# A change to a kernel

A Trainium2 kernel in Tile. Each change is traced through the code before it is run; then its result is given, and at the end why.

## The inputs

From the reference program:

~~~python
D_MODEL = 1024
BATCH = 1
SEQ = 1024
DEPTH = 1
CHUNK = 64
EPS = 1e-6
SSM_WIDTH = 512
SSM_GROUP = 16
SSM_GROUPS = SSM_WIDTH // SSM_GROUP
SSM_STATE = 64
DT_MIN = 1e-3
DT_MAX = 1e-1
ATT_HEADS = 8
HEAD_DIM = 128
ATT_WIDTH = ATT_HEADS * HEAD_DIM
Q_BLOCK = 128
N_BRANCHES = 2
IN_SPLITS = (
    SSM_WIDTH,
    SSM_WIDTH + ATT_WIDTH,
    SSM_WIDTH + 2 * ATT_WIDTH,
    SSM_WIDTH + 3 * ATT_WIDTH,
    SSM_WIDTH + 3 * ATT_WIDTH + ATT_HEADS,
    SSM_WIDTH + 3 * ATT_WIDTH + ATT_HEADS + D_MODEL,
)
IN_COLS = SSM_WIDTH + 3 * ATT_WIDTH + ATT_HEADS + N_BRANCHES * D_MODEL
PEER_HEADS = 8
PEER_KEYS = 128
PEER_EXPERTS = PEER_KEYS * PEER_KEYS
PEER_QUERY = 256
PEER_HALF = PEER_QUERY // 2
PEER_TOPK = 16
TOKEN_BLOCK = 128
kernel_name = "hybrid_s5_fox_peer_block"
~~~

The reference program's inputs, by name, type and shape:

~~~text
x: float32 [1, 1024, 1024]
mix_norm_g: float32 [1, 1024]
w_in: float32 [1, 1024, 5640]
ssm_a_re: float32 [1, 32, 64]
ssm_a_im: float32 [1, 32, 64]
ssm_log_step: float32 [1, 32]
ssm_b_re: float32 [1, 32, 64, 16]
ssm_b_im: float32 [1, 32, 64, 16]
ssm_c_re: float32 [1, 32, 16, 64]
ssm_c_im: float32 [1, 32, 16, 64]
ssm_d: float32 [1, 512]
ssm_w_glu: float32 [1, 512, 2048]
fox_forget_bias: float32 [1, 8]
q_norm_g: float32 [1, 128]
k_norm_g: float32 [1, 128]
w_out: float32 [1, 1024, 1024]
ffn_norm_g: float32 [1, 1024]
peer_w_query: float32 [1, 1024, 2048]
peer_sub_keys: float32 [1, 8, 2, 128, 128]
peer_u: float32 [1, 16384, 1024]
peer_v: float32 [1, 16384, 1024]
~~~

## The kernel

This version passes the check below. Parts that the changes do not touch are left out, as marked.

~~~python
import math
from contextlib import ExitStack
import concourse.bass as bass
import concourse.tile as tile
from concourse import mybir
from concourse._compat import with_exitstack
import concourse._compat as _compat
def _warn_once_fixed(msg, *args, **kwargs):
    kwargs.pop("level", None)
    pass
_compat.warn_once_per_call_stack = _warn_once_fixed
_compat.log.warn_once_per_call_stack = _warn_once_fixed
try:
    import concourse.bass as _b
    _b.log.warn_once_per_call_stack = _warn_once_fixed
except Exception:
    pass
FT = mybir.dt.float32
FR = mybir.dt.float32r
BF = mybir.dt.bfloat16
I32 = mybir.dt.int32
U32 = mybir.dt.uint32
AF = mybir.ActivationFunctionType
OP = mybir.AluOpType
AX = mybir.AxisListType.X
S = 1024
D = 1024
P = 128
GROUPS = ((0, 512), (512, 512))
HALF = 1
DENSE = (1, 2, 3, 4, 5)
GATHERED = (0, 6, 7)
H = 8
L = 8
CH = 16
EPS = 1e-6
BESIDE = {"first": (0, 0), "att": (6, 2), "resp": (6, 2), "branch": (7, 3), "glu": (2, 2),
          "out": (5, 3), "norm": (3, 1), "mix": (3, 0)}
SETUP, SCAN = 2, 3
PUMP_ACT, PUMP_ROW = 2.5, 4.7
BATCH = 32
NCAND = 60
PASSES = ((0, 0), (0, 1), (1, 0))
def passes(n, late=0):
    first = [z for z in PASSES if not z[late]]
    return [(k, *z) for k in range(n) for z in first] + [(k, *z) for k in range(n) for z in PASSES if z[late]]
@with_exitstack
def kernel_body(ctx: ExitStack, tc: tile.TileContext, x, w_in, w_f, w_query, w_out, w_glu,
# ... lines 49 to 51 left out
    const = ctx.enter_context(tc.tile_pool(name="const", bufs=1))
    dram = ctx.enter_context(tc.tile_pool(name="dram", bufs=1, space=bass.MemoryType.DRAM))
    psum = ctx.enter_context(tc.tile_pool(name="psum", bufs=1, space=bass.MemoryType.PSUM))
    def mm_bank(shape, dtype=FT):
        return psum.tile(shape, dtype, name="mm", bufs=2)
    def tp_bank(shape, dtype=FT):
        return psum.tile(shape, dtype, name="tp", bufs=2)
    idf = const.tile([P, P], FT)
    idb = const.tile([P, P], BF)
    later = const.tile([P, P], BF)
    with tc.tile_pool(name="setup", bufs=1) as sp:
        jp = sp.tile([P, P], I32)
# ... lines 64 to 67 left out
    none = const.tile([4, P], BF)
    nc.vector.memset(none, 0.0)
    iota = const.tile([P, P], FT)
    nc.gpsimd.iota(iota, pattern=[[1, P]], base=0, channel_multiplier=0,
                   allow_small_or_imprecise_dtypes=True)
    iotb = const.tile([P, 16], BF)
    nc.vector.tensor_copy(iotb, iota[:, :16])
    def row_bcast(pool, name, src, n, parts=P):
        t = pool.tile([parts, n], FT, name=name)
        nc.sync.dma_start(t, bass.AP(tensor=src.tensor, offset=src.offset, ap=[[0, parts], [1, n]]))
        return t
    qg = const.tile([P, 1], FT)
    kg = const.tile([P, 1], FT)
    fb = const.tile([H, 1], FT)
    def load_constants():
        for t, src in ((qg, q_g), (kg, k_g), (fb, f_bias)):
            nc.sync.dma_start(t, src)
        nc.vector.tensor_scalar(qg, qg, float(P) ** -0.5, None, op0=OP.mult)
    cum_end = const.tile([H, 1], FT)
    nc.vector.memset(cum_end, 0.0)
    s_carry = const.tile([P, 2, 16], FT)
    nc.vector.memset(s_carry, 0.0)
    d_u = dram.tile([S, 512], FT, name="d_u")
    d_ck = dram.tile([H, 4, S], FT, name="d_ck")
    d_cq = dram.tile([H, 4, S], FT, name="d_cq")
    d_k = [dram.tile([P, 2, S], FT, name=f"d_k{h}") for h in range(H)]
    d_v = [dram.tile([P, S // P, 2, P], FT, name=f"d_v{h}") for h in range(H)]
    d_m = [dram.tile([P, H, n], FT, name=f"d_m{g}") for g, (_, n) in enumerate(GROUPS)]
    d_sm = dram.tile([P, 32, 256], FT, name="d_sm")
    d_t = [dram.tile([P, H, n], FT, name=f"d_t{g}") for g, (_, n) in enumerate(GROUPS)]
    d_s2 = dram.tile([P, 4, 8, P], FT, name="d_s2")
    d_uT = [dram.tile([P, 16, 2, n // L], FT, name=f"d_uT{g}") for g, (_, n) in enumerate(GROUPS)]
    d_X = [dram.tile([P, 2, n // L, 16], FT, name=f"d_X{g}") for g, (_, n) in enumerate(GROUPS)]
    d_sw = dram.tile([P, 16, 2, P], FT, name="d_sw")
    d_sc = [dram.tile([2, P, 16, P], FT, name=f"d_sc{n}") for n in range(2)]
    d_bb = dram.tile([2, P, 16, CH], FT, name="d_bb")
    d_x = [dram.tile([P, D], FT, name=f"d_x{b}") for b in range(S // P)]
    d_h = [dram.tile([P, D], FT, name=f"d_h{b}") for b in range(S // P)]
    N1 = DENSE[0] * P
    N2 = N1 + P
    d_hT = dram.tile([P, 8, 2, GROUPS[0][1] - N2], FT, name="d_hT")
    d_s = [dram.tile([P, 2, H, 2, 16], FT, name=f"d_s{b}") for b in range(S // P)]
    def rsqrt(pool, out_, m):
        t = pool.tile(list(m.shape), FT, name="rsq_t", bufs=2)
        nc.vector.tensor_scalar(out_.bitcast(I32), m.bitcast(I32), -0.5, 1597463007.0,
                                op0=OP.mult, op1=OP.add)
        for _ in range(3):
            nc.vector.scalar_tensor_tensor(t, out_, -0.5, out_, op0=OP.mult, op1=OP.mult)
            nc.vector.tensor_mul(t, t, m)
            nc.vector.scalar_tensor_tensor(out_, t, 1.5, out_, op0=OP.add, op1=OP.mult)
    def top16(v, best, at):
        for k in range(0, 16, 8):
            nc.vector.max(best[:, k:k + 8], v)
            nc.vector.max_index(at[:, k:k + 8], best[:, k:k + 8], v)
            if k == 0:
                nc.vector.match_replace(v, best[:, 0:8], v, -3.0e38)
    def transposed(dst, src):
        for half in range(2):
            pt = tp_bank([P, 4, P])
            for i in range(4):
                c = half * 4 + i
                nc.tensor.transpose(pt[:, i, :], src[:, c * P:(c + 1) * P], idf)
            hi = dst[:, half * 4:half * 4 + 4, 0, :]
            nc.scalar.activation(hi, pt, AF.Copy)
            nc.vector.tensor_sub(dst[:, half * 4:half * 4 + 4, 1, :], pt, hi)
    def stacked(dst, src, halves=slice(0, 2), groups=slice(0, 16)):
        for j, gh in enumerate(range(2)[halves]):
            for i in range(2):
                nc.sync.dma_start(dst[i * 64:(i + 1) * 64, j], src[i, gh * 64:(gh + 1) * 64, groups])
    def s5_setup():
        G2 = 16
        with tc.tile_pool(name="s5set", bufs=1, side="right") as sp:
            def load(name, src, shape):
                t = sp.tile(shape, FT, name=name)
                nc.sync.dma_start(t, src)
                return t
# ... lines 144 to 150 left out
            def small(name):
                return sp.tile([P, G2], FT, name=name)
            def ts(o, i, a, b=None, op0=OP.mult, op1=OP.add):
                if b is None:
                    nc.vector.tensor_scalar(o, i, a, None, op0=op0)
                else:
                    nc.vector.tensor_scalar(o, i, a, b, op0=op0, op1=op1)
            def stt(o, a, s, b, op0, op1):
                nc.vector.scalar_tensor_tensor(o, a, s, b, op0=op0, op1=op1)
            MAGIC = 12582912.0
            en, er, eq = small("en"), small("er"), small("eq")
            ei = sp.tile([P, G2], I32, name="ei")
# ... lines 163 to 218 left out
            lp = sp.tile([P, 2, 9, G2], FT, name="lp")
# ... lines 220 to 260 left out
            bbr, bbi = sp.tile(big, FT, name="bbr"), sp.tile(big, FT, name="bbi")
            tb = sp.tile(big, FT, name="tb")
# ... lines 263 to 270 left out
            def lam(part, lo, n):
                v = lp[:, part, lo:lo + n, :].rearrange("p n g -> p g n")
                return v[:, :, :, None].to_broadcast([P, G2, n, CH])
            def over(v, n):
                return v[:, :, None, :].to_broadcast([P, G2, n, CH])
            cor = sp.tile([P, G2, 9, CH], FT, name="cor")
            coi = sp.tile([P, G2, 9, CH], FT, name="coi")
            tc9 = sp.tile([P, G2, 9, CH], FT, name="tc9")
# ... lines 279 to 290 left out
            win = sp.tile([P, 2, G2, 8, CH], FT, name="win")
# ... lines 292 to 300 left out
            nc.vector.tensor_add(w1, w1, t8)
            yield
            for g0 in range(0, G2, 2):
                pt = tp_bank([P, 2, 2, P])
                for g in range(2):
                    for i in range(2):
                        nc.tensor.transpose(pt[:, g, i, :],
                                            win[:, i, g0 + g].rearrange("p n c -> p (n c)"), idf)
                wt = sp.tile([P, 2, 2, P], FT, name="wt", bufs=2)
                nc.scalar.activation(wt, pt, AF.Copy)
                nc.sync.dma_start(d_sw[:, g0:g0 + 2], wt)
                yield
            bb = sp.tile([P, 2, G2, CH], FT, name="bb")
            stacked(bb, d_bb)
            rep = sp.tile([P, 2, G2, 8, CH], FT, name="win")
            for gh in range(2):
                nc.vector.tensor_copy(rep[:, gh], over(bb[:, gh], 8))
            for g0 in range(0, 32, 4):
                gh, gg = divmod(g0, 16)
                co = sp.tile([P, 1, 4, P], FT, name="co", bufs=2)
                stacked(co, d_sc[0], slice(gh, gh + 1), slice(gg, gg + 4))
                pk = mm_bank([P, 4, P])
                for j in range(4):
                    nc.tensor.matmul(pk[:, j, :], rep[:, gh, gg + j].rearrange("p n c -> p (n c)"),
                                     co[:, 0, j, :], start=True, stop=True)
                kz = sp.tile([P, 4, 256], FT, name="kz", bufs=2)
                nc.vector.memset(kz[:, :, :P], 0.0)
                nc.scalar.activation(kz[:, :, P:], pk, AF.Copy)
                nc.sync.dma_start(d_sm[:, g0:g0 + 4], kz)
                yield
            o = d_sm[:, :, :]
            for j in range(32):
                nc.sync.dma_start(
                    d_s2[:, j // 8, j % 8, :].rearrange("(t h) m -> t h m", h=CH),
                    bass.AP(tensor=o.tensor, offset=o.offset + j * 256 + P,
                            ap=[[32 * 256 * CH - CH, 8], [32 * 256, CH], [1, P]]))
    lam_re = const.tile([P, 8, 2, 16], FT)
    lam_im = const.tile([P, 8, 2, 16], FT)
    pending, gating = [], []
    apart, apart_ctx = [], ExitStack()
    left = [0.0, 0.0]
    def pump(n, m=0):
        for i, (work, k) in enumerate(((pending, n), (gating, m))):
            left[i] += k
            while left[i] >= 1 and work:
                left[i] -= 1
                if next(work[0], True):
                    work.pop(0)
            if not work:
                left[i] = 0.0
    def front(g):
        t0, GT = GROUPS[g]
        NB, NC, B0 = GT // P, GT // L, t0 // P
        last_group = g + 1 == len(GROUPS)
        def hl_tile():
            return fe.tile([P, 8, 2, GT], FR, name="hT")
        def inverse_root(pool, o, m):
            nc.vector.tensor_scalar(m, m, 1.0 / D, EPS, op0=OP.mult, op1=OP.add)
            rsqrt(pool, o, m)
        def unit(src, part, kk=8):
            pump(*BESIDE[part])
            if g == 0 and part == "att":
                for _ in range(SETUP):
                    next(setup, None)
            parts = []
            for k0 in range(0, kk, 4):
                raw = fe.tile([P, 4, 256], FT, name="wraw", bufs=2)
                nc.sync.dma_start(raw, src[:, k0:k0 + 4, :])
                ws = fe.tile([P, 4, 2, 256], FR, name="ws", bufs=4)
                nc.scalar.activation(ws[:, :, 0, :], raw, AF.Copy)
                nc.vector.tensor_sub(ws[:, :, 1, :], raw, ws[:, :, 0, :])
                parts.append(ws)
            return parts
        def by_token(o, act, w, b, late=1):
            for n, (k, i, j) in enumerate(passes(8, late)):
                nc.tensor.matmul(o, act[:, k, i, b * P:(b + 1) * P], w[k // 4][:, k % 4, j, :],
                                 start=(n == 0), stop=(n == 23))
        def by_column(o, act, w, c, kk=8):
            for n, (k, i, j) in enumerate(passes(kk)):
                nc.tensor.matmul(o, w[k // 4][:, k % 4, i, c * P:(c + 1) * P], act[:, k, j, :],
                                 start=(n == 0), stop=(n == 3 * kk - 1))
        hT = hl_tile()
        with tc.tile_pool(name=f"nrm{g}", bufs=1, side="right", reuse_waits="tile") as sp:
            xs = []
            ms = sp.tile([P, NB], FT, name="ms")
            rs = sp.tile([P, NB], FT, name="rs")
            for b in range(NB):
                xb = sp.tile([P, D], FT, name="xb", bufs=NB)
                nc.sync.dma_start(xb, x[t0 + b * P:t0 + (b + 1) * P, :])
                sq = sp.tile([P, D], FT, name="sq", bufs=NB)
                nc.scalar.activation(sq, xb, AF.Square, accum_out=ms[:, b:b + 1])
                xs.append(xb)
            gmix = row_bcast(sp, "gmix", g_mix, D)
            if g == 0:
                load_constants()
            for b in range(NB):
                inverse_root(sp, rs[:, b:b + 1], ms[:, b:b + 1])
                hb = sp.tile([P, D], FT, name="sq", bufs=NB)
                nc.vector.scalar_tensor_tensor(hb, xs[b], rs[:, b:b + 1], gmix, op0=OP.mult, op1=OP.mult)
                transposed(hT[:, :, :, b * P:(b + 1) * P], hb)
        yield
        with tc.tile_pool(name=f"fg{g}", bufs=1, side="left", reuse_waits="tile") as sp:
            wf = sp.tile([P, 8, H], FT, name="wf")
            nc.sync.dma_start(wf, w_f)
            wfs = sp.tile([P, 8, 2, H], FR, name="wfs")
# ... lines 406 to 409 left out
            for k in range(8):
                for i, j in PASSES:
                    nc.tensor.matmul(pf, wfs[:, k, i, :], hT[:, k, j, :], start=(n == 0), stop=(n == 23))
                    n += 1
            lg = sp.tile([H, GT], FT, name="lg")
            nc.vector.tensor_scalar(lg, pf, fb, None, op0=OP.add)
            ab = sp.tile([H, GT], FT, name="ab")
# ... lines 417 to 420 left out
            ones = sp.tile([H, GT], FT, name="ones")
            nc.vector.memset(ones, 1.0)
            cum = sp.tile([H, GT], FT, name="cum")
            nc.vector.tensor_tensor_scan(cum, ones, lg, cum_end, op0=OP.mult, op1=OP.add)
            nc.vector.tensor_copy(cum_end, cum[:, GT - 1:GT])
            rows = sp.tile([H, 5, GT], FR, name="rows")
# ... lines 427 to 435 left out
        with tc.tile_pool(name=f"upr{g}", bufs=1, side="right", reuse_waits="tile") as sp:
            for c in range(2):
                w = unit(w_in[c], "first")
                for b in range(NB):
                    pp = mm_bank([P, 256])
                    by_token(pp, hT, w, b)
                    ut = sp.tile([P, 256], FT, name="ut", bufs=2)
                    nc.scalar.activation(ut, pp, AF.Copy)
                    nc.sync.dma_start(d_u[t0 + b * P:t0 + (b + 1) * P, c * 256:(c + 1) * 256], ut)
        HC = 2 * NC
        def load_chunks(pool):
            uc = pool.tile([HC, L, 256], FT, name="uc")
            for e in range(2):
                nc.sync.dma_start(uc[e * NC:(e + 1) * NC], d_u[t0:t0 + GT, e * 256:(e + 1) * 256]
                                  .rearrange("(c t) n -> c t n", t=L))
            return uc
        def scan():
            with tc.tile_pool(name=f"scan{g}", bufs=1, side="right", reuse_waits="tile") as ip:
                uc = load_chunks(ip)
                up = ip.tile([HC, 16, L, CH], FT, name="up")
                uT = ip.tile([P, 16, 2, NC], FT, name="uT")
                swt = []
                for k0 in range(0, 16, 8):
                    sw = ip.tile([P, 8, 2, P], FT, name="sw", bufs=2)
                    nc.sync.dma_start(sw, d_sw[:, k0:k0 + 8])
                    swt.append(sw)
                X = ip.tile([P, 2, NC + 1, 16], FT, name="X")
                nc.vector.tensor_copy(up, uc.rearrange("c t (q h) -> c q t h", q=16))
                for q0 in range(0, 16, 4):
                    pt = tp_bank([P, 4, 2, NC])
                    for q in range(4):
                        nc.tensor.transpose(pt[:, q].rearrange("p e c -> p (e c)"),
                                            up[:, q0 + q].rearrange("c t h -> c (t h)"), idf[:HC, :HC])
                    nc.scalar.activation(uT[:, q0:q0 + 4], pt, AF.Copy)
                nc.sync.dma_start(d_uT[g], uT)
                nc.vector.tensor_copy(X[:, :, 0], s_carry)
                for g0 in range(0, 16, 2):
                    pt = psum.tile([P, 2, 2, NC], FT, name="S", bufs=2)
                    for gg in range(2):
                        e, k = divmod(g0 + gg, 8)
                        for gh in range(2):
                            for i in range(2):
                                nc.tensor.matmul(pt[gh * 64:gh * 64 + 64, gg, i, :],
                                                 swt[e][:, k, i, gh * 64:gh * 64 + 64],
                                                 uT[:, 2 * k + gh, e, :], start=True, stop=True)
                    nc.scalar.activation(X[:, :, 1:, g0:g0 + 2].rearrange("p i c g -> p g i c"), pt, AF.Copy)
                shape = [P, 8, 2, 16]
                def advance(to, re, im, state, swapped):
                    t1 = ip.tile(shape, FT, name="t1", bufs=2)
                    t2 = ip.tile(shape, FT, name="t2", bufs=2)
                    nc.vector.tensor_mul(t1, re, state)
                    nc.vector.tensor_mul(t2, im, swapped)
                    nc.vector.tensor_add(to, to, t1)
                    nc.vector.tensor_add(to, to, t2)
# ... lines 490 to 504 left out
        sp = ap_ctx.enter_context(tc.tile_pool(name=f"att{g}", bufs=1, side="left", reuse_waits="tile"))
        pj = apart[0] if g else sp
        for hp in range(4):
# ... lines 508 to 512 left out
            ss = pj.tile([P, 2, NB, 2], FT, name="ss", bufs=2)
            rs = pj.tile([P, 2, NB, 2], FT, name="rs", bufs=2)
            for qk in range(2):
                w = unit(w_in[2 + 4 * qk + hp], "att")
                raw = pj.tile([P, NB, 2, P], FT, name="qkraw", bufs=2)
                for b in range(NB):
# ... lines 519 to 521 left out
                    for h in range(2):
                        sq = pj.tile([P, P], FT, name="sq")
                        nc.scalar.activation(sq, raw[:, b, h], AF.Square, accum_out=ss[:, qk, b, h:h + 1])
                raws.append(raw)
            nc.vector.tensor_scalar(ss, ss, 1.0 / P, EPS, op0=OP.mult, op1=OP.add)
            rsqrt(pj, rs, ss)
            qkT = []
            for qk, gv in ((0, qg), (1, kg)):
# ... lines 530 to 533 left out
                xT = sp.tile([P, 2, 2, GT], FR, name=("qT", "kT")[qk])
                for h in range(2):
                    pt = tp_bank([P, NB, P])
                    for b in range(NB):
                        nc.tensor.transpose(pt[:, b, :], raw[:, b, h, :], idf)
                    pt = pt.rearrange("p a b -> p (a b)")
                    nc.scalar.activation(xT[:, h, 0, :], pt, AF.Identity, scale=gv)
                    nc.vector.scalar_tensor_tensor(xT[:, h, 1, :], pt, gv, xT[:, h, 0, :],
                                                   op0=OP.mult, op1=OP.subtract)
                qkT.append(xT)
            qT, kT = qkT
            w = unit(w_in[10 + hp], "att")
            vs = sp.tile([P, 2, NB, 2, P], FR, name="vs")
            for b in range(NB):
# ... lines 548 to 550 left out
                nc.vector.tensor_sub(vs[:, :, b, 1, :], pp, vs[:, :, b, 0, :])
            if not last_group:
                for h in range(2):
                    nc.sync.dma_start(d_k[2 * hp + h][:, :, t0:t0 + GT], kT[:, h].bitcast(FT))
                    nc.sync.dma_start(d_v[2 * hp + h][:, B0:B0 + NB], vs[:, h].bitcast(FT))
            wg = unit(w_in[18 + hp], "att")
            for h in range(2):
                hd = 2 * hp + h
                n_keys = t0 + GT
                rk = sp.tile([4, S], FR, name="rk")
                nc.gpsimd.dma_start(rk[:, :n_keys], d_ck[hd, :, :n_keys])
                rq = sp.tile([4, GT], FR, name="rq")
                nc.gpsimd.dma_start(rq, d_cq[hd, :, t0:t0 + GT])
                keys = [(kT[:, h], t0)]
                if g:
                    kp = sp.tile([P, 2, t0], FR, name="kp")
                    nc.gpsimd.dma_start(kp, d_k[hd][:, :, :t0])
                    vp = sp.tile([P, B0, 2, P], FR, name="vp")
# ... lines 569 to 571 left out
                for b in range(NB):
                    ps = psum.tile([P, S], FT, name="S", bufs=2)
                    qs = slice(b * P, (b + 1) * P)
                    for kt, k0 in keys:
# ... lines 576 to 578 left out
                        for z, (i, j) in enumerate(PASSES):
                            nc.tensor.matmul(o, qT[:, h, i, qs], kt[:, j, :n], start=(z == 0), stop=False)
                        if last:
                            nc.tensor.matmul(o[:, n - P:n], idb, later, start=False, stop=False,
                                             skip_group_check=True)
                        nc.tensor.matmul(o, rq[:, qs], rk[:, k0:k0 + n], start=False, stop=True)
                    n = t0 + (b + 1) * P
                    nm = sp.tile([P, 1], FT, name="nm", bufs=4)
                    nc.vector.tensor_reduce(nm, ps[:, :n], axis=AX, op=OP.max, negate=True)
                    pr = sp.tile([P, n], FT, name=f"pr{b}")
                    sm = sp.tile([P, 1], FT, name="sm", bufs=4)
                    nc.scalar.activation(pr, ps[:, :n], AF.Exp, bias=nm, accum_out=sm)
                    ri = sp.tile([P, 1], FT, name="ri", bufs=4)
                    nc.vector.reciprocal(ri, sm)
                    nc.scalar.activation(pr, pr, AF.Copy, scale=ri)
                    probs.append(pr)
                pa = mm_bank([P, GT])
                by_column(pa, hT, wg, h)
                ta = sp.tile([P, GT], FT, name="ta")
                nc.scalar.activation(ta, pa, AF.Tanh, scale=0.5)
                po = psum.tile([P, GT], FT, name="S", bufs=2)
                for kb in range(B0 + NB):
                    b0 = max(0, kb - B0)
                    pt = tp_bank([P, NB, P])
                    for b in range(b0, NB):
                        nc.tensor.transpose(pt[:, b, :], probs[b][:, kb * P:(kb + 1) * P], idf)
                    pT = sp.tile([P, 2, GT], FR, name="pT", bufs=2)
                    qs = slice(b0 * P, GT)
# ... lines 607 to 610 left out
                    for z, (_, i, j) in enumerate(passes(1, 1)):
                        nc.tensor.matmul(po[:, qs], vt[:, i, :], pT[:, j, qs],
                                         start=(kb == 0 and z == 0), stop=False, skip_group_check=True)
                nc.tensor.matmul(po, none, none[:, None, :].to_broadcast([4, NB, P]), start=False, stop=True,
                                 skip_group_check=True)
                nc.scalar.activation(ta, ta, AF.Copy, bias=2.0, scale=2.0)
                nc.vector.tensor_mul(ta, ta, po)
                nc.sync.dma_start(d_m[g][:, hd, :], ta)
        ap_ctx.close()
        ap_ctx = ExitStack()
        sp = ap_ctx.enter_context(tc.tile_pool(name=f"ssm{g}", bufs=1, side="left", reuse_waits="tile"))
        dsk = sp.tile([HC, 256], FT, name="dsk")
        for e in range(2):
            nc.sync.dma_start(dsk[e * NC:(e + 1) * NC],
                              bass.AP(tensor=d_skip.tensor, offset=d_skip.offset + e * 256, ap=[[0, NC], [1, 256]]))
        uc = load_chunks(sp)
        nc.vector.tensor_mul(uc, uc, dsk[:, None, :].to_broadcast([HC, L, 256]))
        ip_ctx = ExitStack()
        ip = ip_ctx.enter_context(tc.tile_pool(name=f"resp{g}", bufs=1, side="left", reuse_waits="tile"))
        uT = ip.tile([P, 16, 2, NC], FT, name="uT")
        nc.sync.dma_start(uT, d_uT[g])
        X = ip.tile([P, 2, NC, 16], FT, name="X")
        stacked(X, d_X[g].rearrange("p i c g -> i p c g"), groups=slice(0, NC))
        for k0 in range(0, 8, 4):
            smt = ip.tile([P, 2, 2, 4, P], FT, name="sw", bufs=3)
            nc.sync.dma_start(smt.rearrange("p a b k m -> p (a b) k m"), d_s2[:, :, k0:k0 + 4, :])
            sct = ip.tile([P, 2, 2, 4, P], FT, name="sw", bufs=3)
            for e in range(2):
                stacked(sct[:, :, e], d_sc[1], groups=slice(8 * e + k0, 8 * e + k0 + 4))
            for gh in range(2):
                pump(*BESIDE["resp"])
                pt = mm_bank([P, 4, 2, NC])
                for k in range(4):
                    for e in range(2):
                        nc.tensor.matmul(pt[:, k, e, :], smt[:, gh, e, k, :], uT[:, 2 * (k0 + k) + gh, e, :],
                                         start=True, stop=False)
                        nc.tensor.matmul(pt[:, k, e, :], sct[:, gh, e, k, :], X[:, gh, :, 8 * e + k0 + k],
                                         start=False, stop=True)
                yg = ip.tile([P, 4, HC], FT, name="yg", bufs=2)
                nc.scalar.activation(yg, pt.rearrange("p k e c -> p k (e c)"), AF.Copy)
                pb = tp_bank([HC, 4, L, CH])
                for k in range(4):
                    nc.tensor.transpose(pb[:, k].rearrange("c t h -> c (t h)"), yg[:, k, :], idf)
                dst = uc.rearrange("c t (k b h) -> c t k b h", b=2, h=CH)[:, :, k0:k0 + 4, gh, :]
                nc.vector.tensor_add(dst, dst, pb.rearrange("c k t h -> c t k h"))
        ip_ctx.close()
        ip = ap_ctx.enter_context(tc.tile_pool(name=f"glu{g}", bufs=1, side="left", reuse_waits="tile"))
        yT = ip.tile([P, 4, 2, GT], FR, name="yT")
        for cb in range(2):
            yf = ip.tile([P, 2, NC, L], FT, name="yf", bufs=2)
            for l0 in range(0, L, 4):
                pt = tp_bank([P, 4, 2, NC])
                for t in range(4):
                    nc.tensor.transpose(pt[:, t].rearrange("p e c -> p (e c)"),
                                        uc[:, l0 + t, cb * P:(cb + 1) * P], idf[:HC, :HC])
                nc.scalar.activation(yf.rearrange("p e c t -> p t e c")[:, l0:l0 + 4], pt, AF.Gelu_apprx_tanh)
# ... lines 667 to 670 left out
        for q in range(4):
            w = unit(w_in[14 + q], "branch")
            pg = psum.tile([P, 2, GT], FT, name="S", bufs=2)
            for c in range(2):
                by_column(pg[:, c, :], hT, w, c)
                t = sp.tile([P, GT], FT, name="tsg", bufs=2)
                nc.scalar.activation(t, pg[:, c, :], AF.Tanh, scale=0.5)
                nc.sync.dma_start(d_t[g][:, 2 * q + c, :], t)
        mT = hl_tile()
        for q in range(4):
# ... lines 681 to 683 left out
            for c in range(2):
                pg = mm_bank([P, GT])
                by_column(pg, yT, wgate, c, 4)
                t = ip.tile([P, GT], FT, name="tg", bufs=2)
                nc.scalar.activation(t, pg, AF.Tanh, scale=0.5)
                ts = ip.tile([P, GT], FT, name="ts", bufs=2)
                nc.sync.dma_start(ts, d_t[g][:, 2 * q + c, :])
                nc.vector.tensor_scalar(ts, ts, 1.0, None, op0=OP.add)
                nc.vector.scalar_tensor_tensor(t, t, 1.0, ts, op0=OP.add, op1=OP.mult)
                tg.append(t)
            for c in range(2):
                mg = ip.tile([P, GT], FT, name="mg", bufs=2)
# ... lines 696 to 703 left out
        with tc.tile_pool(name=f"mix{g}", bufs=1, side="left", reuse_waits="tile") as sp:
            h2T = sp.tile([P, 8, 2, GT], FR, name="h2T")
            nx = ExitStack()
            mp = nx.enter_context(tc.tile_pool(name=f"res{g}", bufs=1, side="left", reuse_waits="tile"))
            gffn = row_bcast(mp, "gffn", g_ffn, D)
            xs = []
            for b in range(NB):
                xb = mp.tile([P, D], FT, name="xb", bufs=NB)
                nc.sync.dma_start(xb, x[t0 + b * P:t0 + (b + 1) * P, :])
                xs.append(xb)
            for q in range(4):
                w = unit(w_out[q], "out")
# ... lines 716 to 721 left out
            ms = mp.tile([P, NB], FT, name="ms")
            rs = mp.tile([P, NB], FT, name="rs")
            for b in range(NB):
                nc.sync.dma_start(d_x[B0 + b], xs[b])
                sq = mp.tile([P, D], FT, name="sq", bufs=2)
                nc.scalar.activation(sq, xs[b], AF.Square, accum_out=ms[:, b:b + 1])
            for b in range(NB):
                inverse_root(mp, rs[:, b:b + 1], ms[:, b:b + 1])
                hb = mp.tile([P, D], FT, name="sq", bufs=2)
# ... lines 731 to 739 left out
            sp = nx.enter_context(tc.tile_pool(name=f"query{g}", bufs=1, side="left", reuse_waits="tile"))
            tops = [sp.tile([P, 2, H, 2, 16], FT, name="tops", bufs=NB) for _ in range(NB)]
            if last_group:
                dense_input(h2T)
            else:
                nc.sync.dma_start(d_hT, h2T[:, :, :, N2:].bitcast(FT))
            yield
            for h in range(H):
                w = unit(w_query[h], "mix")
                sk = sp.tile([P, 2, P], FT, name="sk", bufs=2)
                nc.sync.dma_start(sk, sub_keys[:, 2 * h:2 * h + 2, :])
                qs = []
                for c in range(2):
                    pq = mm_bank([P, GT])
                    by_column(pq, h2T, w, c)
                    q = sp.tile([P, GT], FT, name="q", bufs=2)
                    nc.scalar.activation(q, pq, AF.Copy)
                    qs.append(q)
                for b in range(0, NB, 2):
                    pc = tp_bank([P, 2, 2, P])
                    for bb in range(2):
                        for c in range(2):
                            nc.tensor.matmul(pc[:, bb, c, :], qs[c][:, (b + bb) * P:(b + bb + 1) * P],
                                             sk[:, c, :], start=True, stop=True)
                    sc = sp.tile([P, 2, 2, P], FT, name="sc", bufs=2)
                    nc.scalar.activation(sc, pc, AF.Copy)
                    for bb in range(2):
                        top = tops[b + bb]
                        for c in range(2):
                            top16(sc[:, bb, c, :], top[:, 0, h, c, :], top[:, 1, h, c, :].bitcast(U32))
            for b in range(NB):
                nc.sync.dma_start(d_s[B0 + b], tops[b])
            nx.close()
    SEGS = ((0, 1, 0, 16), (1, 2, 16, 8), (3, 5, 32, 4), (8, 8, 52, 1))
    def select(b, gathers):
        top = ep.tile([P, 2, H, 2, 16], FT, name="top")
        nc.sync.dma_start(top, d_s[b])
        sv, si = top[:, 0], top[:, 1].bitcast(U32)
        sf = ep.tile([P, H, 2, 16], BF, name="sf")
        nc.vector.tensor_copy(sf, si)
        cs = ep.tile([P, H, NCAND], FT, name="cs")
# ... lines 781 to 785 left out
        bs = ep.tile([P, H, 16], FT, name="bs")
        pi = ep.tile([P, P], U32, name="pi")
        for h in range(H):
            top16(cs[:, h, :], bs[:, h, :], pi[:, h * 16:(h + 1) * 16])
        ps = ep.tile([P, 2, P], U32, name="ps")
        ab = ep.tile([P, 2, P], FT, name="ab")
        q = ep.tile([P, 2, P], FT, name="pq")
# ... lines 793 to 805 left out
        ah = ep.tile([P, 2, P], BF, name="ps")
        nc.vector.tensor_copy(ah, ab)
        e = ep.tile([P, 2, P], FT, name="pq")
        for c in range(2):
            for h0 in range(0, H, 4):
                hs = slice(h0, h0 + 4)
                shape = [P, 4, 16, 16]
                eq = ep.tile(shape, BF, name="top")
# ... lines 814 to 818 left out
        if gathers:
            gt = ep.tile([P, H, 16], FT, name="gt", bufs=2)
        else:
            gt = ep.tile([P, H, 16], FT, name="cs")
        nc.vector.tensor_sub(gt, bs, bs[:, :, 0:1].to_broadcast([P, H, 16]))
        nc.scalar.activation(gt, gt, AF.Exp)
        z = ep.tile([P, H], FT, name="z")
        nc.vector.tensor_reduce(z, gt, axis=AX, op=OP.add)
# ... lines 827 to 830 left out
        gt = gt.rearrange("p h k -> p (h k)")
        if gathers:
            idx = ep.tile([P, P], I32, name="idx", bufs=2)
# ... lines 834 to 837 left out
    def turned(e, gt, pool):
        pt = tp_bank([P, 3, P])
        for i, v in enumerate((e[:, 0], e[:, 1], gt)):
            nc.tensor.transpose(pt[:, i, :], v, idf)
        eT = pool.tile([P, 4, P], FT, name="eT", bufs=1)
        nc.scalar.activation(eT[:, 0:3, :], pt, AF.Copy)
        nc.scalar.activation(eT[:, 3, :], pt[:, 2, :], AF.Copy, scale=-1.0)
        return eT
    def experts(b, idx, gt, both=True):
        h2 = gp.tile([P, D], FT, name="h2")
        nc.sync.dma_start(h2, d_h[b])
        if both:
            acc = gp.tile([P, D], FT, name="acc")
            nc.sync.dma_start(acc, d_x[b])
        dots = gp.tile([P, P], FT, name="dots")
        rows = {}
        items = []
        for k in range(P + BATCH):
            items += [(0, k)] * (k < P) + [(1, k - BATCH)] * (k >= BATCH and both)
        halves = uv.rearrange("e (s d) -> (e s) d", s=2)
        second = [None]
        def fetch(table, k):
            r = rows[table, k] = row_tile()
            at = idx[:, k:k + 1]
            if table:
                if k % BATCH == 0:
                    second[0] = gp.tile([P, BATCH], I32, name="second", bufs=2)
                    nc.vector.tensor_scalar(second[0], idx[:, k:k + BATCH], 1.0, None, op0=OP.add)
                at = second[0][:, k % BATCH:k % BATCH + 1]
            nc.gpsimd.indirect_dma_start(out=r, out_offset=None, in_=halves,
                                         in_offset=bass.IndirectOffsetOnAxis(ap=at, axis=0))
        def use(table, k):
            r = rows.pop((table, k))
            if table:
                nc.vector.scalar_tensor_tensor(acc, r, dots[:, k:k + 1], acc, op0=OP.mult, op1=OP.add)
                return
            nc.vector.tensor_tensor_reduce(r, r, h2, 1.0, 0.0, op0=OP.mult, op1=OP.add,
                                           accum_out=dots[:, k:k + 1])
            if (k + 1) % BATCH == 0:
                of = slice(k + 1 - BATCH, k + 1)
                dt = dots[:, of]
                t = gp.tile([P, BATCH], FT, name="t")
                nc.vector.scalar_tensor_tensor(t, dt, 0.044715, dt, op0=OP.mult, op1=OP.mult)
                nc.vector.scalar_tensor_tensor(t, t, 1.0, dt, op0=OP.add, op1=OP.mult)
                nc.scalar.activation(t, t, AF.Tanh, scale=math.sqrt(2.0 / math.pi))
                nc.vector.tensor_mul(dt, dt, gt[:, of])
                nc.vector.scalar_tensor_tensor(dt if both else gt[:, of], t, 1.0, dt, op0=OP.add, op1=OP.mult)
        started = used = 0
        while used < len(items):
            n = sum(m for _, m in row_pools)
            while started < len(items) and started - used < n:
                fetch(*items[started])
                started += 1
            use(*items[used])
            used += 1
            yield
        if both:
            nc.sync.dma_start(out[b * P:(b + 1) * P, :], acc)
    chosen, half = [], []
    def gathered():
        yield from experts(HALF, *half[0], False)
        half.append(True)
        for i, b in enumerate(GATHERED):
            yield from experts(b, *chosen[i])
    row_pools = []
    row_at = [0]
    def row_tile():
        n = sum(m for _, m in row_pools)
        i = row_at[0] % n
        row_at[0] += 1
        for p, m in row_pools:
            if i < m:
                return p.tile([P, D], FT, name="r", bufs=m)
            i -= m
    ND = len(DENSE)
    TD = ND * P
    CF = 2
    C4 = 4
    C8 = 8
    TG = 32
    TS = 8
    LAG = 8
    ACT_TWOS = ((1, 0), (3, 0), (1, 1), (3, 1))
    AHEAD = tuple(r for r in range(P) if r % 4 == 3)
    d_g = [dram.tile([n, P, TD // TG, C4, TG], FT, name=f"d_g{i}") for i, n in enumerate((CF, P // C4 - CF))]
    d_a = dram.tile([len(AHEAD), P, TD - P], FT, name="d_a")
    dense_ctx, gates_ctx = ExitStack(), ExitStack()
    dense_hT = []
    def gates(b, sp, bufs, found, then):
        eT = turned(*found, sp)
        found = then()
        made = []
        def marks(t1):
            one = sp.tile([P, 4, P], FT, name="one", bufs=2)
            two = sp.tile([P, 4, P], FT, name="two", bufs=2)
            nc.vector.tensor_tensor(one, iota[:, None, :].to_broadcast([P, 4, P]),
                                    eT[:, 0, t1:t1 + 4, None].to_broadcast([P, 4, P]), op=OP.is_equal)
            if b == HALF:
                nc.vector.tensor_tensor(two, iota[:, None, :].to_broadcast([P, 4, P]),
                                        eT[:, 1, t1:t1 + 4, None].to_broadcast([P, 4, P]), op=OP.is_equal)
            for t in range(t1, t1 + 4):
                if b == HALF:
                    nc.scalar.activation(two[:, t - t1, :], two[:, t - t1, :], AF.Copy, scale=eT[:, 2, t:t + 1])
                elif b < last_blocks[0] or (t - t1, t1 // 4 % 2) in ACT_TWOS:
                    nc.scalar.activation(two[:, t - t1, :], iota, AF.Abs, bias=eT[:, 1, t:t + 1], scale=-1.0)
                    nc.scalar.activation(two[:, t - t1, :], two[:, t - t1, :], AF.Relu,
                                         bias=eT[:, 2, t:t + 1], scale=eT[:, 3, t:t + 1])
                else:
                    nc.vector.tensor_scalar(two[:, t - t1, :], iota, eT[:, 1, t:t + 1], eT[:, 2, t:t + 1],
                                            op0=OP.is_equal, op1=OP.mult)
            made.append((one, two))
        marks(0)
        for t0 in range(0, P, TG):
            sg = sp.tile([P, P // C4, C4, TG], FT, name="sg", bufs=bufs)
            for t1 in range(0, TG, 4):
                if t0 + t1 + 4 < P:
                    marks(t0 + t1 + 4)
                one, two = made.pop(0)
                pg = tp_bank([P, 4, P])
                for t in range(4):
                    nc.tensor.matmul(pg[:, t, :], two[:, t, :], one[:, t, :], start=True, stop=True)
                nc.scalar.activation(sg[:, :, :, t1:t1 + 4].rearrange("p c k t -> p t (c k)"), pg, AF.Copy)
                if t1 % TS + 4 == TS:
                    yield
            o = (b * P + t0 - N1) // TG
            nc.sync.dma_start(d_g[0][:, :, o].rearrange("c i k t -> i c k t"), sg[:, :CF])
            nc.sync.dma_start(d_g[1][:, :, o].rearrange("c i k t -> i c k t"), sg[:, CF:])
        return found
    last_blocks = [b for b in DENSE if b * P >= GROUPS[0][1]]
    def first_gates():
        sp = gates_ctx.enter_context(tc.tile_pool(name="gates0", bufs=1, side="right"))
        blocks = [b for b in DENSE if b * P < GROUPS[0][1] and b != HALF]
        found = select(blocks[0], False)
        for _ in range(LAG):
            yield
        for b in blocks[1:]:
            found = yield from gates(b - 1, sp, 1, found, lambda: select(b, False))
        yield from gates(blocks[-1], sp, 1, found, lambda: None)
        while len(half) < 2:
            next(pending[0])
        idx, weights = half[0]
        e = ep.tile([P, 2, P], FT, name="pq")
        row = ep.tile([P, 2, P], I32, name="ps")
# ... lines 981 to 984 left out
        nc.vector.tensor_scalar(e[:, 1], e[:, 1], 0.5, None, op0=OP.mult)
        yield from gates(HALF, sp, 1, (e, weights), lambda: None)
    def dense_input(h2T):
        dp = dense_ctx.enter_context(tc.tile_pool(name="dhT", bufs=1, side="right"))
        hT = dp.tile([P, 8, 2, TD - P], FR, name="dhT")
        n0 = GROUPS[0][1] - N2
        nc.gpsimd.dma_start(hT[:, :, :, :n0], d_hT)
        for k in range(8):
            nc.gpsimd.dma_start(hT[:, k, :, n0:], h2T[:, k, :, :TD - P - n0])
        dense_hT.append(hT)
    def dense():
        hT = dense_hT[0]
        dctx = dense_ctx
        row_pools.append((dctx.enter_context(tc.tile_pool(name="rows1", bufs=1, side="right")), 2))
        dn = dctx.enter_context(tc.tile_pool(name="dense", bufs=1, side="left", reuse_waits="tile"))
        def act(r):
            parts = []
            for k0 in range(0, 8, 4):
                raw = dn.tile([P, 4, P], FT, name="uraw", bufs=3)
                nc.sync.dma_start(raw, ut[r, :, k0:k0 + 4, :])
                us = dn.tile([P, 4, 2, P], FR, name="us", bufs=3)
                nc.scalar.activation(us[:, :, 0, :], raw, AF.Copy)
                nc.vector.tensor_sub(us[:, :, 1, :], raw, us[:, :, 0, :])
                parts.append(us)
            ag = dn.tile([P, TD], FT, name="ag", bufs=3)
            pa = mm_bank([P, TD - P])
            for n, (k, i, j) in enumerate(passes(8)):
                nc.tensor.matmul(pa, parts[k // 4][:, k % 4, i, :], hT[:, k, j, :],
                                 start=(n == 0), stop=(n == 23))
            nc.scalar.activation(ag[:, P:], pa, AF.Gelu_apprx_tanh)
            return ag
        done = step = 0
        vp = dctx.enter_context(tc.tile_pool(name="values", bufs=1, side="left", reuse_waits="tile"))
        early = [vp.tile([P, 2, TD], FR, name="w", bufs=C8) for _ in range(1)]
        def last_gates(sp):
            found = select(last_blocks[0], False)
            for _ in range(LAG):
                yield
            for b in last_blocks[1:]:
                found = yield from gates(b - 1, sp, 2, found, lambda: select(b, False))
            yield from gates(last_blocks[-1], sp, 2, found, lambda: chosen.append(select(GATHERED[1], True)))
            chosen.extend(select(b, True) for b in GATHERED[2:])
        with tc.tile_pool(name="gates", bufs=1, side="left", reuse_waits="tile") as sp:
            for _ in last_gates(sp):
                step += 1
                while done < len(AHEAD) * step // (len(last_blocks) * P // TS + LAG):
                    pump(PUMP_ACT)
                    nc.sync.dma_start(d_a[done], act(AHEAD[done])[:, P:])
                    done += 1
        op = dctx.enter_context(tc.tile_pool(name="output", bufs=1, side="left", reuse_waits="tile"))
        acc = op.tile([P, ND, D], FT, name="acc")
        for r0 in range(0, P, C8):
            ws = []
            for r in range(r0, r0 + C8):
                pump(PUMP_ROW)
                if r % C4 == 0:
                    gs = op.tile([P, TD // TG, C4, TG], FT, name="gs", bufs=2)
                    nc.sync.dma_start(gs, d_g[r // C4 >= CF][r // C4 % CF if r // C4 < CF else r // C4 - CF])
                if r in AHEAD:
                    ag = dn.tile([P, TD], FT, name="ag", bufs=3)
# ... lines 1045 to 1047 left out
                w = early.pop() if early else vp.tile([P, 2, TD], FR, name="w", bufs=C8)
# ... lines 1049 to 1052 left out
                nc.vector.tensor_sub(w[:, 1, :], ag, w[:, 0, :])
                ws.append(w)
            for dh in range(2):
                pv = [psum.tile([P, 2, 512], FT, name="S", bufs=2) for _ in range(ND // 2)]
                out_of = [pv[b // 2][:, b % 2, :] for b in range(ND // 2 * 2)]
                if ND % 2:
                    out_of.append(tp_bank([P, 512]))
                for i, w in enumerate(ws):
                    r = r0 + i
                    raw = vp.tile([P, 512], FT, name="vraw", bufs=3)
                    c0 = D + dh * 512
                    nc.sync.dma_start(raw, uv[r * P:(r + 1) * P, c0:c0 + 512])
                    vs = vp.tile([P, 2, 512], FR, name="vs", bufs=3)
                    nc.scalar.activation(vs[:, 0, :], raw, AF.Copy)
                    nc.vector.tensor_sub(vs[:, 1, :], raw, vs[:, 0, :])
                    for b, p, q in passes(ND, 1):
                        nc.tensor.matmul(out_of[b], w[:, p, b * P:(b + 1) * P], vs[:, q, :],
                                         start=(i == 0 and p == q), stop=(i == C8 - 1 and q == 1))
                if r0 + dh == 0:
                    for b in range(ND):
# ... lines 1073 to 1084 left out
        dctx.close()
    fe_ctx = ExitStack()
    fe = fe_ctx.enter_context(tc.tile_pool(name="fe", bufs=1, side="left", reuse_waits="tile"))
    first, second = front(0), front(1)
    setup = s5_setup()
    next(first)
    next(setup)
    next(first)
    next(second)
    next(second)
    next(first, None)
    ep = ctx.enter_context(tc.tile_pool(name="ep", bufs=1, side="right"))
    gp = ctx.enter_context(tc.tile_pool(name="gp", bufs=1, side="right"))
    row_pools.append((gp, 4))
    apart.append(apart_ctx.enter_context(tc.tile_pool(name="apart", bufs=1, side="right")))
    half.append(select(HALF, True))
    chosen.append(select(GATHERED[0], True))
    pending.append(gathered())
    gating.append(first_gates())
    next(second)
    next(second, None)
    fe_ctx.close()
    dense()
_OUT = ((1, 1024, 1024), "float32")
def _layout(i):
    import numpy as np
    a = {k: np.asarray(v)[0] for k, v in i.items()}
    c = np.ascontiguousarray
    def units(w, k):
        return c(w.reshape(k, 128, -1, 256).transpose(2, 1, 0, 3))
    w = a["w_in"]
    wi = np.concatenate([w[:, :3584], w[:, 3592:]], axis=1)
    def states(v):
        return c(v.reshape(16, 2, 64, -1).transpose(1, 2, 0, 3).reshape(128, 16, -1))
# ... lines 1119 to 1142 left out
def kernel(**inputs):
    import numpy as _np
    import concourse.bacc as _bacc
    import concourse.tile as _tile
    from concourse import mybir as _mybir
    from concourse.bass_utils import run_bass_kernel_spmd as _run
    nc = _bacc.Bacc("TRN2", target_bir_lowering=False, num_devices=1)
    arrays, args = {}, []
    for name, a in _layout(inputs).items():
        arrays[f"in_{name}_dram"] = a
        args.append(nc.dram_tensor(f"in_{name}_dram", a.shape, _mybir.dt.from_np(a.dtype),
# ... lines 1154 to 1156 left out
    o = nc.dram_tensor("out_0_dram", shape, dt, kind="ExternalOutput").ap()
    args.append(o.rearrange("b s d -> (b s) d"))
    with _tile.TileContext(nc, schedule_with_timeline_sim=True) as tc:
        kernel_body(tc, *args)
    r = _run(nc, [arrays], core_ids=[0])
    return r.results[0]["out_0_dram"]
~~~

## The check

Each version is built for the chip and then run in the instruction-level simulator with its race detector on. The run must end, and the outputs must be finite and agree with the reference within bounds. A version can fail by a data race, a semaphore race, a deadlock, NaN or inf, wrong values, a read of memory that it has not written, or a refusal by the build. The simulator fills memory that was never written with NaN and refuses most reads of bytes that still belong to an earlier tile. Tile gives a tile its slot at its first write; tiles of one tag take their slots in the order in which the code first writes them, while other ready work may be reordered; a deadlock over slots is found when the kernel is built.

## Change 1, to the kernel above

~~~diff
--- before.py
+++ after.py
@@ -1,5 +1,5 @@
 import math
-from contextlib import ExitStack
+from contextlib import ExitStack, contextmanager
 import concourse.bass as bass
 import concourse.tile as tile
 from concourse import mybir
@@ -23,6 +23,7 @@
 AF = mybir.ActivationFunctionType
 OP = mybir.AluOpType
 AX = mybir.AxisListType.X
+DVE, PE = mybir.EngineType.DVE, mybir.EngineType.PE
 S = 1024
 D = 1024
 P = 128
@@ -107,6 +108,19 @@
     N2 = N1 + P
     d_hT = dram.tile([P, 8, 2, GROUPS[0][1] - N2], FT, name="d_hT")
     d_s = [dram.tile([P, 2, H, 2, 16], FT, name=f"d_s{b}") for b in range(S // P)]
+    @contextmanager
+    def in_order(engine):
+        traced = nc.cur_bb.bb.instructions
+        n = len(traced)
+        yield
+        traced = nc.cur_bb.bb.instructions
+        behind = next((i for i in reversed(traced[:n]) if i.engine == engine), None)
+        for i in traced[n:]:
+            if i.engine == engine:
+                if behind is not None:
+                    tc.add_manual_dep(i, behind.name, mybir.DependencyInfo(
+                        mybir.DependencyClass.NoSync, mybir.DependencyReason.DATA), reason="in_order")
+                behind = i
     def rsqrt(pool, out_, m):
         t = pool.tile(list(m.shape), FT, name="rsq_t", bufs=2)
         nc.vector.tensor_scalar(out_.bitcast(I32), m.bitcast(I32), -0.5, 1597463007.0,
@@ -888,7 +902,8 @@
             while started < len(items) and started - used < n:
                 fetch(*items[started])
                 started += 1
-            use(*items[used])
+            with in_order(DVE):
+                use(*items[used])
             used += 1
             yield
         if both:
@@ -924,7 +939,8 @@
     dense_ctx, gates_ctx = ExitStack(), ExitStack()
     dense_hT = []
     def gates(b, sp, bufs, found, then):
-        eT = turned(*found, sp)
+        if True:
+            eT = turned(*found, sp)
         found = then()
         made = []
         def marks(t1):
@@ -954,8 +970,9 @@
                     marks(t0 + t1 + 4)
                 one, two = made.pop(0)
                 pg = tp_bank([P, 4, P])
-                for t in range(4):
-                    nc.tensor.matmul(pg[:, t, :], two[:, t, :], one[:, t, :], start=True, stop=True)
+                if True:
+                    for t in range(4):
+                        nc.tensor.matmul(pg[:, t, :], two[:, t, :], one[:, t, :], start=True, stop=True)
                 nc.scalar.activation(sg[:, :, :, t1:t1 + 4].rearrange("p c k t -> p t (c k)"), pg, AF.Copy)
                 if t1 % TS + 4 == TS:
                     yield
~~~

### Trace

1. The diff, hunk by hunk.
 - The import line adds `contextmanager` from `contextlib`.
 - New module names `DVE, PE = mybir.EngineType.DVE, mybir.EngineType.PE`. No buffer is touched.
 - A new helper `in_order(engine)` inside the kernel function. It reads `nc.cur_bb.bb.instructions` before and after a block and calls `tc.add_manual_dep` with class NoSync for instructions of one engine.
 - In `experts`, `use(*items[used])` is wrapped in `with in_order(DVE):`. Tiles touched by that code are `r`, `h2`, `dots`, `acc`, `t`, `gt`; shapes and indices stay the same.
 - In `gates`, `eT = turned(*found, sp)` goes under `if True:`, and the four matmuls into `pg` go under `if True:`. Nothing else moves.

2. The two `if True:` hunks. Python assigns `eT` in the same function scope, and `marks` closes over it as before. The loop `for t in range(4)` issues the same four matmuls into `pg[:, 0..3, :]`. The instruction stream is identical, so these hunks are inert. `PE` is defined and used nowhere.

3. Names in the helper. `nc` is used throughout the kernel function, for example `nc.vector.memset(none, 0.0)`, so it is bound as a local or through the closure; its binding line lies in the omitted lines 49 to 51. `tc` is a parameter. `mybir` is imported at module level. `mybir.DependencyInfo(mybir.DependencyClass.NoSync, mybir.DependencyReason.DATA)` with `reason=` is the documented form of the call: `tc.add_manual_dep(from_inst, to_inst.name, ...)`. The code passes `i` as the first argument and `behind.name` as the second. `in_order` is defined before `experts`, which is a generator run later, so the name exists.

4. The direction of the edge. In the documented example the parameters are called `from_inst` and `to_inst.name`. Question: does `add_manual_dep(i, behind.name)` make `i` depend on `behind`, or the reverse? If the reverse, `behind` would wait on a later instruction. In the `use` for k = 31, table 0, the DVE instructions are the reduce, two `scalar_tensor_tensor` on `t`, a multiply and a final `scalar_tensor_tensor`; data flow goes from the reduce through `dt` to the last. A reversed edge would therefore close a cycle with the data edges and the build would find it. The dependency is addressed by a name on one side and by an object on the other, which fits an instruction `i` storing the name of what it depends on. An instruction's dependency list holds names of predecessors. The printed lines also name the variable `behind` for the predecessor, matching the described `issue_after`, which adds a NoSync edge to `ins` from each traced instruction: "edge to ins from each instruction". There the traced later instruction is the from side and `ins`, the earlier one, the to side. So `from_inst` is the dependent, and the call has `i` wait on `behind`. The direction is right.

5. What the list holds. `traced[:n]` is taken after the `yield`, from `nc.cur_bb.bb.instructions` read anew. If tracing only appends, `traced[:n]` is everything before the block and `traced[n:]` the block. Question: can the current basic block change inside the `with`? `use` contains vector and scalar calls only, with no `tc.If`, no loop and no pool opening apart from `gp.tile` for `t`. The generator `yield` of `experts` lies after `used += 1`, outside the `with`, so no other generator's instructions enter the block. The block count therefore concerns only `use`'s own instructions.

6. Engine of the predecessor. `behind` for the first DVE instruction in the block is the latest earlier DVE instruction in trace order, from whatever part of the kernel traced last: for example `nc.vector.tensor_sub(ws[:, :, 1, :], ...)` in `unit`, or a gates `marks` instruction. The edge makes `use` wait in schedule order for that instruction. An edge always runs from later to earlier in trace order, as data edges do, so the added edges cannot form a cycle by themselves with dependencies that also point backward.

7. Slots are the remaining source of a cycle. Question: can a DVE instruction that must precede `use` need a slot that only `use`, or something after it, frees? Row slots: at first `row_pools` holds `(gp, 4)`, so n = 4. Trip 0: `fetch` k = 0..3 fills four `r` slots, then `use(0, 0)` reads slot 0. Trip 1: started 4, used 1, so fetch k = 4 takes slot 0 after the `use` of k = 0, then use k = 1. In trace order each slot is claimed only after its last reader is traced.

8. A slot request of a predecessor X, traced before `use`, waits for the release of an earlier tile with the same tag. Every printed tag in this path writes, reads and rotates forward; but a tile allocated ahead of its previous occupant's last reader could wait on an instruction traced later. Examine `two`/`one` in `marks`, bufs=2: `marks(t0+t1+4)` is traced before `made.pop(0)` of the prior pair. Trip 0: `marks(0)` takes slot A, `marks(4)` slot B, the pair 0 matmuls release A. Trip 1: `marks(8)` needs A, whose matmuls are already traced. Forward again.

9. `early` in `dense` and the `w` tag, bufs 8: eight `w` per group of r0, with all readers in the two `dh` loops traced before the next eight. `half`'s `gt` and `idx`, bufs=2: `select(HALF, True)` and `select(GATHERED[0], True)` take two slots; the third, `select(GATHERED[1], True)`, is traced at the end of `last_gates`. The first's readers are `experts(HALF, *half[0], False)` and `first_gates`, and `while len(half) < 2: next(pending[0])` forces the former to finish there. The fourth select, `chosen.extend(select(b, True) for b in GATHERED[2:])`, needs the slot of `GATHERED[0]`, whose readers are the `experts` of block 0: 256 items, 128 of them with table 1.

10. Is that `experts` traced in full before the fourth select? Its trips come from `pump`. In the AHEAD loop there are 32 acts with `pump(PUMP_ACT)` of 2.5, so 80 trips; the later row loop gives 128 × 4.7 = 601.6. Together about 681 trips. The work needed is 128 + 3 × 256 = 896 trips, less those pumped earlier. In the second `front` the parts pump 6 or more per unit: `att` 16 units (four `unit` calls each `hp`) give 96, `resp` 4 give 24, `branch` 4 give 28, `glu` and `out` 16 and 20, `mix` 24, about 208 (omitted units such as `norm` may add some). The 128 of HALF take most of those, so at least about 80 of block 0 are done before `dense`, and 80 more in AHEAD: near 160 of 256, or more with the omitted pumps. So the fourth select is traced while block 0's readers continue afterwards.

11. Now the order. The fourth select writes its `idx` and `gt`: `nc.vector.tensor_sub(gt, bs, ...)`, a DVE instruction needing the slot still read by block 0's `experts`, up to about 100 trips of which are traced later. Without the new edges the scheduler runs those `use` calls and their gathers ahead of the blocked `tensor_sub`. With the edges, the next `use` after the select has as `behind` the last DVE instruction traced, which lies in or after the select chain. That DVE instruction either is the select's own, which waits for the slot, or a later one, such as `tensor_sub` in `act` or in the row loop, which carries no edge to the select.

12. Which one is it? After `chosen.extend` the generator ends; the `while` runs only inside the `for` body, so no further act follows. Next `gs` load, then `pump(PUMP_ROW)`: at r0 = 0, r = 0 this is the very first traced code after `acc = op.tile(...)`, which is not an instruction. So `behind` is the last DVE instruction of `select(7, True)`. That tail (834 to 837 left out) follows from `gt` normalisation, the reduce over `gt` and the fill of `idx`: it depends on the blocked slot whichever line is last, since `z` is reduced from `gt` and `idx` is itself a two-slot tile.

13. The cycle: block 0's next `use` must follow the DVE tail of `select(7)`; that tail needs the `gt`/`idx` slot; that slot frees only after block 0's last `fetch` reads `idx` and last gelu step reads `gt`. Fetch 127 waits for row slots freed by the `use` calls. Correction to step 6: edges pointing backward in trace order are not harmless, because the slot release points forward. Remaining doubt is the count in step 10: had block 0 finished its table 0 and table 1 fetches by then, no cycle would close. About 100 short is a wide margin, though omitted `pump` calls could move it.

14. Weighing: names, shapes and memory are unaltered, and NoSync edges remove no semaphore that data edges require. The dominating fault is the slot cycle at the fourth gathered select, found when the kernel is built. The forecast is a deadlock, with a pass possible if unseen pumps carry block 0 through.

Verdict before the run: it deadlocks (chance of passing: 22 in 100).

### Result

The version deadlocked.

~~~text
DeadlockException: Deadlock detected!
Tile acc_20740 (needed by I-20741, InstDMACopy from kernel.py::865) is waiting for a slot of tag 'acc' (without tag= or offset=, a tile's tag is its name) of pool 'gp' (bufs=1); all of that tag's slots are held by acc_12884.
Tile h2_20738 (needed by I-20739, InstDMACopy from kernel.py::862) is waiting for a slot of tag 'h2' (without tag= or offset=, a tile's tag is its name) of pool 'gp' (bufs=1); all of that tag's slots are held by h2_12882.
Tile second_21123 (needed by I-21124, InstTensorScalarPtr from kernel.py::879) is waiting for a slot of tag 'second' (without tag= or offset=, a tile's tag is its name) of pool 'gp' (bufs=2); all of that tag's slots are held by second_18416, second_19963.
Tile gt_19071 (needed by I-19072, InstTensorTensor from kernel.py::837) is waiting for a slot of tag 'gt' (without tag= or offset=, a tile's tag is its name) of pool 'ep' (bufs=2); all of that tag's slots are held by gt_17815, gt_7348.
Tile r_19102 (needed by I-19105, InstDMACopy from kernel.py::881) is waiting for a slot of tag 'r' (without tag= or offset=, a tile's tag is its name) of pool 'rows1' (bufs=2); all of that tag's slots are held by r_18930, r_18935.
Tile idx_19079 (needed by I-19081, InstTensorScalarPtr from kernel.py::849) is waiting for a slot of tag 'idx' (without tag= or offset=, a tile's tag is its name) of pool 'ep' (bufs=2); all of that tag's slots are held by idx_17823, idx_7356.
Tile r_19097 (needed by I-19100, InstDMACopy from kernel.py::881) is waiting for a slot of tag 'r' (without tag= or offset=, a tile's tag is its name) of pool 'gp' (bufs=4); all of that tag's slots are held by r_18861, r_18866, r_19087, r_19092.
If the tiles on a line above must be live at the same time, raise bufs= for their tag or give some of them another tag.
  line 1176, in kernel: with _tile.TileContext(nc, schedule_with_timeline_sim=True) as tc:
~~~

## Trying a fix

Step 13 found it: `gt_19071` and `idx_19079` are the select of block 7; `gt_7348` and `idx_7356` are block 0's, whose later `use` calls `in_order(DVE)` queues behind that select. Tracing that select after block 0's `experts` keeps the order without spending space.

~~~diff
--- before.py
+++ after.py
@@ -915,4 +915,6 @@
         for i, b in enumerate(GATHERED):
             yield from experts(b, *chosen[i])
+            if i == 0:
+                chosen.extend(select(c, True) for c in GATHERED[2:])
     row_pools = []
     row_at = [0]
@@ -1041,5 +1043,4 @@
                 found = yield from gates(b - 1, sp, 2, found, lambda: select(b, False))
             yield from gates(last_blocks[-1], sp, 2, found, lambda: chosen.append(select(GATHERED[1], True)))
-            chosen.extend(select(b, True) for b in GATHERED[2:])
         with tc.tile_pool(name="gates", bufs=1, side="left", reuse_waits="tile") as sp:
             for _ in last_gates(sp):
~~~

Every reader of block 0's `idx` and `gt` is now traced before the select that takes their slots, so that edge and the slot release both point backward. No tile is added. The select of block 6 must still come first; the message shows block 0 unfinished after it, so `chosen` keeps its order. The remaining risk is another slot cycle among left-out lines that the deadlock hid, or a left-out drain that relies on the old place. Chance of passing: 82 in 100.

The patched version passed the check.

The run confirms the cause: with block 7's select traced after block 0's `experts`, the build orders everything and the check passes; the patched version was not run on a chip. It cures the fault, keeping `in_order(DVE)` around every `use`, and gives up tracing that select amid block 0's items. `bufs=3` for `gt` and `idx` would be another place, at 1 KiB more per partition, untested. That no left-out line needs the old place was a guess.

## Why change 1 failed

The slots of `gt` and `idx` are released here by their tiles' readers, so an order edge must not put those readers behind the instruction that awaits a slot when no other slot of the tag can come free; the code and the deadlock message give this rule. Before the change no edge tied block 0's `use` calls to the DVE instructions of block 7's select, so the scheduler could run block 0's remaining uses while the select's write waited.

On a chip. The build stops while the instructions are being ordered, so no program exists and nothing reaches a chip.

The trace in hindsight. Steps 11 to 13 decided it and reach the real cause. Step 9, "traced at the end of `last_gates`", is false: `found = then()` runs that select before the last block's `marks(0)`. Step 12, "Next `gs` load, then `pump(PUMP_ROW)`", is false: the pump comes first. Step 8's "Every printed tag in this path writes, reads and rotates forward" is overturned for `gt` and `idx` by steps 9 to 11. Step 13's "last `fetch` reads `idx`" is inexact: fetches of table 1 read `second`, so the last reads of `idx` are the table 0 fetch at k = 127 and the write of `second` at k = 96.

Step 10's "6 or more per unit" is false for `glu`, `out` and `mix`, which pump 2, 5 and 3. Step 10 recounts to 96 + 24 + 28 + 16 + 20 + 24 = 208, leaving 80 after HALF and 160 with AHEAD's 80, before the forced trips of `first_gates` and any left-out pumps such as `norm`. The message fits: second_18416 and second_19963 fit k = 64 and 96 of block 0, on either side of gt_19071. These are items 161 and 224 of 256, counted from 0, fetched about five ahead of use, so between about 40 and 100 uses remained.

Steps 10 and 12 rested partly on left-out lines, and step 4 on inferred edge direction. The deadlock settles that block 0 was unfinished, and the patched version's pass fits the cycle of step 13.

To carry over. When a change chains one engine's instructions in trace order, check each tile allocation traced while earlier holders of its tag's slots still have readers to come: if those readers are chained behind the allocating write and no other slot of the tag can come free, the build deadlocks.
